# Handing three first-tile weight residuals of layer 0 to GpSimd and reordering the second tile of the first FFN group

A Trainium2 kernel in raw Bass, reviewed for correctness before it was run.

## The reference

~~~python
import jax, jax.numpy as jnp
from jax import lax
import numpy as np
D_MODEL = 1024
BATCH = 1
SEQ = 1024
DEPTH = 2
N_A_LAYERS = DEPTH // 2
N_B_LAYERS = DEPTH - N_A_LAYERS
POOL_WINDOWS = (2, 4, 8, 16)
N_POOL_GROUPS = len(POOL_WINDOWS)
POOL_GROUP = D_MODEL // N_POOL_GROUPS
HEAD_DIM = 64
N_HEADS = D_MODEL // HEAD_DIM
N_KV_HEADS = 4
GQA_GROUP = N_HEADS // N_KV_HEADS
WINDOW = 128
BLOCK = 128
ROPE_THETA = 10000.0
D_FF = ((8 * D_MODEL + 3 * 256 - 1) // (3 * 256)) * 256
PLE_DIM = 256
RMS_EPS = 1e-6
NEG_INF = -1e30
kernel_name = "yoco_pool_swa_sink_hybrid"
def rms_norm(x, g):
    xf = x.astype(jnp.float32)
    y = xf * lax.rsqrt(jnp.mean(xf * xf, axis=-1, keepdims=True) + RMS_EPS)
    return (y * g.astype(jnp.float32)).astype(x.dtype)
def rope_tables(seq):
    inv = 1.0 / (ROPE_THETA ** (jnp.arange(0, HEAD_DIM, 2, dtype=jnp.float32) / HEAD_DIM))
    ang = jnp.arange(seq, dtype=jnp.float32)[:, None] * inv[None, :]
    return jnp.cos(ang), jnp.sin(ang)
def apply_rope(x, cos, sin):
    xf = x.astype(jnp.float32)
    half = HEAD_DIM // 2
    x1, x2 = xf[..., :half], xf[..., half:]
    c = cos[None, :, None, :]
    s = sin[None, :, None, :]
    return jnp.concatenate([x1 * c - x2 * s, x2 * c + x1 * s], axis=-1).astype(x.dtype)
def multiscale_pool(x, w_pool, pool_scale):
    b, s, _ = x.shape
    xf = x.astype(jnp.float32).reshape(b, s, N_POOL_GROUPS, POOL_GROUP)
    cs = jnp.cumsum(xf, axis=1)
    t = jnp.arange(s)
    pooled = []
    for g, w in enumerate(POOL_WINDOWS):
        csg = cs[:, :, g]
        lower = jnp.concatenate([jnp.zeros((b, w, POOL_GROUP), jnp.float32), csg[:, :s - w]], axis=1)
        cnt = jnp.minimum(t + 1, w).astype(jnp.float32)[None, :, None]
        pooled.append((csg - lower) / cnt - xf[:, :, g])
    pooled = jnp.stack(pooled, axis=2).astype(x.dtype)
    y = jnp.einsum('bsgc,gcd->bsgd', pooled, w_pool).reshape(b, s, D_MODEL)
    return y * pool_scale
def sliding_window_sink_attention(q, k, v, sinks):
    b, s = q.shape[0], q.shape[1]
    nb = s // BLOCK
    qb = q.reshape(b, nb, BLOCK, N_KV_HEADS, GQA_GROUP, HEAD_DIM)
    def band(t):
        tb = t.reshape(b, nb, BLOCK, N_KV_HEADS, HEAD_DIM)
        prev = jnp.concatenate([jnp.zeros_like(tb[:, :1]), tb[:, :-1]], axis=1)
        return jnp.concatenate([prev, tb], axis=2)
    kb, vb = band(k), band(v)
    scores = jnp.einsum('bnqkgd,bnskd->bnkgqs', qb, kb).astype(jnp.float32) * (HEAD_DIM ** -0.5)
    blk = jnp.arange(nb)[:, None, None] * BLOCK
    qpos = blk + jnp.arange(BLOCK)[None, :, None]
    kpos = blk - BLOCK + jnp.arange(2 * BLOCK)[None, None, :]
    diff = qpos - kpos
    valid = (diff >= 0) & (diff < WINDOW) & (kpos >= 0)
    scores = jnp.where(valid[None, :, None, None], scores, NEG_INF)
    sink = sinks.astype(jnp.float32).reshape(N_KV_HEADS, GQA_GROUP)[None, None, :, :, None, None]
    sink = jnp.broadcast_to(sink, scores.shape[:-1] + (1,))
    probs = jax.nn.softmax(jnp.concatenate([scores, sink], axis=-1), axis=-1)[..., :-1]
    out = jnp.einsum('bnkgqs,bnskd->bnqkgd', probs.astype(v.dtype), vb)
    return out.reshape(b, s, N_HEADS * HEAD_DIM)
def swiglu(x, w_gate, w_up, w_down):
    return (jax.nn.silu(x @ w_gate) * (x @ w_up)) @ w_down
def setup_inputs(seed: int = 0) -> dict:
    key = jax.random.key(seed)
    ks = jax.random.split(key, 20)
    f32 = jnp.float32
    def nrm(k, shape, fan_in):
        return jax.random.normal(k, shape, f32) * (fan_in ** -0.5)
    def gain(k, shape):
        return 1.0 + 0.05 * jax.random.normal(k, shape, f32)
    return {
        "x": jax.random.normal(ks[0], (BATCH, SEQ, D_MODEL), f32),
        "p": jax.random.normal(ks[1], (DEPTH, BATCH, SEQ, PLE_DIM), f32),
        "mix_pre_g": gain(ks[2], (DEPTH, D_MODEL)),
        "mix_post_g": gain(ks[3], (DEPTH, D_MODEL)),
        "ffn_pre_g": gain(ks[4], (DEPTH, D_MODEL)),
        "ffn_post_g": gain(ks[5], (DEPTH, D_MODEL)),
        "pool_w": nrm(ks[6], (N_A_LAYERS, N_POOL_GROUPS, POOL_GROUP, POOL_GROUP), POOL_GROUP),
        "pool_scale": 1.0 + 0.1 * jax.random.normal(ks[7], (N_A_LAYERS, D_MODEL), f32),
        "kv_norm_g": gain(ks[8], (D_MODEL,)),
        "w_k": nrm(ks[9], (D_MODEL, N_KV_HEADS * HEAD_DIM), D_MODEL),
        "w_v": nrm(ks[10], (D_MODEL, N_KV_HEADS * HEAD_DIM), D_MODEL),
        "w_q": nrm(ks[11], (N_B_LAYERS, D_MODEL, N_HEADS * HEAD_DIM), D_MODEL),
        "w_o": nrm(ks[12], (N_B_LAYERS, N_HEADS * HEAD_DIM, D_MODEL), N_HEADS * HEAD_DIM),
        "sinks": 0.5 * jax.random.normal(ks[13], (N_B_LAYERS, N_HEADS), f32),
        "w_ff_gate": nrm(ks[14], (DEPTH, D_MODEL, D_FF), D_MODEL),
        "w_ff_up": nrm(ks[15], (DEPTH, D_MODEL, D_FF), D_MODEL),
        "w_ff_down": nrm(ks[16], (DEPTH, D_FF, D_MODEL), D_FF),
        "ple_norm_g": gain(ks[17], (DEPTH, D_MODEL)),
        "w_ple_gate": nrm(ks[18], (DEPTH, D_MODEL, D_MODEL), D_MODEL),
        "w_ple_proj": nrm(ks[19], (DEPTH, PLE_DIM, D_MODEL), PLE_DIM),
    }
def reference(x, p, mix_pre_g, mix_post_g, ffn_pre_g, ffn_post_g, pool_w, pool_scale,
              kv_norm_g, w_k, w_v, w_q, w_o, sinks, w_ff_gate, w_ff_up, w_ff_down,
              ple_norm_g, w_ple_gate, w_ple_proj):
    b, s, _ = x.shape
    cos, sin = rope_tables(s)
    h = x
    k_shared = None
    v_shared = None
    for i in range(DEPTH):
        hn = rms_norm(h, mix_pre_g[i])
        if i < N_A_LAYERS:
            m = multiscale_pool(hn, pool_w[i], pool_scale[i])
        else:
            j = i - N_A_LAYERS
            q = apply_rope((hn @ w_q[j]).reshape(b, s, N_HEADS, HEAD_DIM), cos, sin)
            m = sliding_window_sink_attention(q, k_shared, v_shared, sinks[j]) @ w_o[j]
        h = h + rms_norm(m, mix_post_g[i])
        f = swiglu(rms_norm(h, ffn_pre_g[i]), w_ff_gate[i], w_ff_up[i], w_ff_down[i])
        h = h + rms_norm(f, ffn_post_g[i])
        gate = jax.nn.sigmoid(rms_norm(h, ple_norm_g[i]) @ w_ple_gate[i])
        h = h + (p[i] @ w_ple_proj[i]) * gate
        if i == N_A_LAYERS - 1:
            hk = rms_norm(h, kv_norm_g)
            k_shared = apply_rope((hk @ w_k).reshape(b, s, N_KV_HEADS, HEAD_DIM), cos, sin)
            v_shared = (hk @ w_v).reshape(b, s, N_KV_HEADS, HEAD_DIM)
    return h
_drawn_inputs = setup_inputs
def setup_inputs(seed=0):
    import zlib
    import numpy as np
    out = dict(_drawn_inputs(seed))
    spreads = {}
    factors = {'sinks': 8.0, 'ple_norm_g': 6.444}
    for name, (base, spread) in spreads.items():
        noise = np.random.default_rng([zlib.crc32(name.encode()), seed]).standard_normal(out[name].shape)
        drawn = base * np.exp(spread * noise) if base else spread * noise
        out[name] = __import__('jax').numpy.asarray(drawn.astype(out[name].dtype))
    for name, factor in factors.items():
        out[name] = (out[name] * factor).astype(out[name].dtype)
    return out
~~~

## The kernel before

This version passed the check below.

Parts that the change does not touch are left out, as marked.

~~~python
from contextlib import ExitStack
import numpy as np
import concourse.bass as bass
from concourse import mybir
P = 128
F32 = mybir.dt.float32
F32R = mybir.dt.float32r
BF16 = mybir.dt.bfloat16
ALU = mybir.AluOpType
ACT = mybir.ActivationFunctionType
AX = mybir.AxisListType
D = 1024
SEQ = 1024
TILES = SEQ // P
PAIRS = TILES // 2
KD = D // P
HALF = 512
HEAD = 64
HEADS = D // HEAD
KV_HEADS = 4
GQA = HEADS // KV_HEADS
WINDOWS = (2, 4, 8, 16)
LONGEST = max(WINDOWS)
D_FF = 2816
GROUP = 256
GROUPS = D_FF // GROUP
PLE = 256
EPS = 1e-6
NEG = -2.0 ** 103
SLOTS = 6
ORDER = ("A11", "S3", "S2", "A12", "S1", "A22", "S4")
ORDER_FIRST = ("A11", "A12", "S3", "S2", "S1", "A22", "S4")
ORDER_LAST = ("A11", "S3", "S2", "A12", "A22", "S1", "S4")
def constants():
# ... lines 35 to 46 left out
    out = {
# ... lines 48 to 50 left out
        "turned_cos": np.tile(np.cos(turned_angle), (4, 1)) * HEAD ** -0.5,
        "turned_sin": np.tile(np.concatenate([-np.sin(turned_angle), np.sin(turned_angle)]), (2, 1)) * HEAD ** -0.5,
# ... lines 53 to 59 left out
def trunk(nc, I, out):
    ctx = ExitStack()
    with ctx:
        credited = []
        def sem(name):
            return ctx.enter_context(nc.semaphore(name))
# ... lines 66 to 84 left out
        def sb(name, shape, dt=F32):
            return ctx.enter_context(nc.sbuf_tensor(name, shape, dt))
        def region(name, elements, *uses):
            views = {}
            for use in uses:
                with ExitStack() as inner:
                    for n, shape, dt in use:
                        views[n] = inner.enter_context(nc.sbuf_tensor(n, shape, dt))
# ... lines 93 to 99 left out
        H_VIEWS = region("H_or_query_weights", TILES * D, [("H", [P, TILES * D], F32)],
                         weights("w_q0", [P, KD, GROUP]) + weights("w_q1", [P, KD, GROUP]))
        H = H_VIEWS["H"]
        KIB = 256
# ... lines 104 to 107 left out
        PIECES = [P, 4, 4, P]
        FORM = [P, 4, P]
        GAIN_VIEWS = region("gain_or_late_activations", D, [("gain", [P, D], F32)], [("act_late", [P, 2, HALF], F32)])
        gain, ACT_LATE = GAIN_VIEWS["gain"], GAIN_VIEWS["act_late"]
        Z = region("Z", 186 * KIB,
# ... lines 113 to 163 left out
        A = B = DD = E = Z
# ... lines 165 to 178 left out
        ps = ctx.enter_context(nc.psum_tensor("ps", [P, 8, HALF], F32))
        def banks(b, n=2):
            return ps[:, b:b + n, :].rearrange("p b c -> p (b c)")
        spill = nc.dram_tensor("residual_spill", (2, P, TILES * D), F32, kind="Internal").ap()
# ... lines 183 to 244 left out
        TURN = ("xn", "turned", "hi", "lo")
        MEAN = ("ssum", "mean", "rstd")
        POST = ("ssum2", "mean2", "rstd2", "scaled", "added")
        EMBED = ("p_hi", "p_lo")
        S = {}
# ... lines 250 to 257 left out
        h_back, q_tables = x_loaded[6:8]
        def moved(count):
            return 16 + 32 * count
        pool_gain_loaded = sem("pool_gain_loaded")
# ... lines 262 to 351 left out
        FN = {e: sem_c(f"ffn_norm_{e}") for e in ("ssum", "mean", "rstd", "xn", "turned", "hi", "lo", "raw")}
# ... lines 353 to 451 left out
        GAIN = {"ffn0": 1, "ple0": 2, "kv": 3, "q": 4, "ffn1": 5, "ple1": 6}
        POSTG = {"pool": 1, "ffn0": 2, "o": 3, "ffn1": 4}
        w_pool = (B["w_pool_hi"], B["w_pool_lo"])
        s_pool = S["pool"]
        def pool_band(pe, i, p):
# ... lines 457 to 462 left out
            for c in range(KD):
# ... lines 464 to 466 left out
                last = pe.matmul(o, pool_xn[p][:, c * P:(c + 1) * P], band[:, w, :], start=True, stop=first)
                if not first:
                    last = pe.matmul(o[:, 0:LONGEST], pool_xn[1 - p][:, c * P:(c + 1) * P], B["band_before"][:, w, :],
                                     start=False, stop=True)
# ... lines 471 to 480 left out
        def pool_normed(act, i, p):
            s = s_pool
            if p == 0:
                act.wait_ge(s["turned"][1], s.free("turned", i))
            elif not isinstance(i, int) or i > 0:
                act.wait_ge(s["turned"][0], s.done("turned", i))
            act.wait_ge(s["rstd"][p], s.done("rstd", i))
            act.activation(pool_xn[p][:, :], H[:, tile(i, p)], ACT.Copy, scale=rstd[p]).then_inc(s["xn"][p], 1)
        W = {n: (Z[f"{n.lower()}_hi"], Z[f"{n.lower()}_lo"]) for n in ORDER}
        X = {"A11": xb["b11"], "S3": xb["t3"], "S2": xb["t2"], "A12": xb["b21"], "S1": xb["t1"], "A22": xb["t4"],
             "S4": xb["b22"]}
        W_RAW = {n: Z[f"{n.lower()}_raw"] for n in ORDER + ("A21",)}
        m7, up0_last, act_late = Z["m7"], Z["up0_last"], ACT_LATE
        QUARTER = 2 * P
        ab_raw, ac_raw, s4_raw = Z["d_ab_raw"], Z["d_ac_raw"], Z["d_s4_raw"]
        def act_forms(place):
            ab, ac, s4 = [[Z[f"{place}_{x}_{part}"] for part in ("hi", "lo")] for x in ("ab", "ac", "s4")]
            return {"A11": [x[:, 0, :] for x in ab], "A12": [x[:, 1, :] for x in ab], "S2": [x[:, 2, :] for x in ab],
                    "A22": [x[:, 3, :] for x in ab], "S3": [x[:, 0, :] for x in ac], "S1": [x[:, 1, :] for x in ac],
                    "S4": [x[:, :] for x in s4]}
        DA, DA_LAST = act_forms("d"), act_forms("e")
        wd_hi, wd_lo, wd_raw = Z["wd_hi"], Z["wd_lo"], Z["wd_raw"]
        DB = {"A11": 0, "S3": 1, "A12": 2, "S4": 3, "S1": 4, "S2": 5, "A22": 6}
        DOWN = (("S3", 0, 7), ("A11", 0, 4), ("A11", 1, 3), ("S3", 1, 6), ("A12", 0, 4), ("S2", 0, 5), ("A12", 1, 3),
                ("S2", 1, 7), ("S1", 0, 5), ("A22", 0, 6), ("S1", 1, 7), ("S4", 0, 5), ("A22", 1, 3), ("S4", 1, 7))
        ADDS = (("S3", 0, 1, 0), ("S3", 0, 1, 1), ("S3", 1, 1, 0), ("S3", 1, 1, 1), ("A12", 0, 0, 0), ("A12", 1, 0, 0),
                ("S1", 0, 1, 1), ("A22", 0, 1, 0), ("S1", 1, 1, 1), ("S4", 0, 0, 1), ("A22", 1, 1, 0), ("S4", 1, 0, 1))
        F = {
            "product": sem_c("ffn_product_ready"), "copied": sem_c("ffn_bank_copied"),
            "form_loaded": {n: sem(f"ffn_loaded_{n.lower()}") for n in W_RAW},
            "form_sum": {e: sem_c(f"ffn_form_summed_{e}") for e in ("vector", "pool")},
            "form_hi": sem_c("ffn_form_hi_done"), "form": {e: sem_c(f"ffn_form_ready_{e}") for e in ("vector", "pool")},
            "wd_loaded": [sem(f"ffn_loaded_down{t}") for t in range(2)], "wd_sum": sem("ffn_down_form_summed"),
            "wd_hi": sem("ffn_down_hi_done"), "wd": sem("ffn_down_weights_ready"),
            "t_hi": sem("ffn_x_form_hi_done"), "t": sem("ffn_x_form_ready"),
            "silu": sem_c("ffn_silu_done"),
            "up0": sem_c("ffn_up0_done"), "up1": sem_c("ffn_up1_done"), "act": sem_c("ffn_act_done"),
            "late_sum": sem("ffn_last_form_summed"), "late_form": sem("ffn_last_form_ready"),
            "d_sum": sem("ffn_act_form_summed"), "d_hi": sem("ffn_act_form_hi_done"), "d_form": sem("ffn_act_form_ready"),
            "down": sem("ffn_down_product_ready"), "d_copied": sem("ffn_down_bank_copied"), "summed": sem("ffn_down_summed"),
            "spilled": sem("ffn_spilled"), "back": [sem(f"ffn_back_loaded{j}") for j in range(TILES)],
            "ssum2": sem("ffn_out_ssum"), "mean2": sem("ffn_out_mean"), "rstd2": sem("ffn_out_rstd"),
            "scaled": sem("ffn_out_scaled"),
        }
        PRODUCTS, SUMMED = len(DOWN), len(ADDS)
        SUMS = ("S3", "S1", "S2", "S4")
        def tau(L, g, t):
            return 2 * (GROUPS * L + g) + t
        def half_of(L, g, h):
            return 2 * (GROUPS * L + g) + h
        def is_first(g, t):
            return isinstance(g, int) and g == 0 and t == 0
        def is_last(g, t):
            return isinstance(g, int) and g == GROUPS - 1 and t == 1
        def following(g, t):
            return (g, 1) if t == 0 else (g + 1, 0)
        def preceding(g, t):
            return (g, 0) if t == 1 else (g - 1, 1)
        def nth(name, L, g, t):
            order = ORDER_FIRST if is_first(g, t) else ORDER_LAST if is_last(g, t) else ORDER
            return 1 + 7 * tau(L, g, t) + order.index(name) + 1
        def nth_hi(name, L, g, t):
            return 1 + 7 * tau(L, g, t) + (ORDER_FIRST if is_first(g, t) else ORDER).index(name) + 1
        def ready(name, L, g, t):
            early, late = ("A11", "S3", "S2"), ("A12", "S1", "A22", "S4")
            vector, pool = 1 + L * 7 * (GROUPS + 1), 1 + L * 7 * (GROUPS - 1)
            if is_first(g, t):
                return F["form"]["vector"], vector + ORDER_FIRST.index(name) + 1
            if t == 1:
                if name in early and not (isinstance(g, int) and g == 0):
                    return F["form"]["pool"], pool + 7 * g - 3 + early.index(name) + 1
                return F["form"]["vector"], vector + 7 * g + 7 + (early + late).index(name) + 1
            return ((F["form"]["vector"], vector + 7 * g + 7 + early.index(name) + 1) if name in early else
                    (F["form"]["pool"], pool + 7 * g - 7 + late.index(name) + 1))
        def summed(name, L, g, t):
            vector, pool = 1 + L * 4 * GROUPS, 1 + L * 4 * GROUPS
            if is_first(g, t):
                return F["form_sum"]["pool"], pool + SUMS.index(name) + 1
            if t == 1:
                if name != "S4" and not (isinstance(g, int) and g == 0):
                    return F["form_sum"]["pool"], pool + 4 * g + 1 + SUMS.index(name) + 1
                return F["form_sum"]["vector"], vector + 4 * g + SUMS.index(name) + 1
            return ((F["form_sum"]["vector"], vector + 4 * g + SUMS.index(name) + 1) if name != "S4" else
                    (F["form_sum"]["pool"], pool + 4 * g + 1))
        def nth_copy(c, L, g, t):
            return 1 + 3 * tau(L, g, t) + c + 1
        def nth_down(name, j, u):
            return PRODUCTS * (u + 1) + [x[:2] for x in DOWN].index((name, j)) + 1
        def nth_add(k, u):
            return SUMMED * (u + 1) + k + 1
        def ffn_load(sp, name, source, L, g, t):
            w = I["w_ff_gate" if source[1] == "1" else "w_ff_up"][L].rearrange("(k p) n -> p k n", p=P)
            k = 4 * (int(source[2]) - 1)
            sp.dma_start(W_RAW[name][:, :, :], w[:, k:k + 4, bass.ds(g * GROUP + t * P, P)]
                         ).then_inc(F["form_loaded"][name], 16)
# ... lines 576 to 583 left out
        def ffn_load_tile(sp, L, g, t):
            if not is_first(g, t):
                ffn_load_after(sp, "S4", "a12", L, g, t, preceding(g, t))
            if not is_last(g, t):
                n = following(g, t)
                ffn_load_after(sp, "A11", "a11", L, *n, (g, t))
                sp.wait_ge(*summed("S4", L, g, t))
                ffn_load(sp, "A21", "a21", L, *n)
                for name, source in (("S3", "a11"), ("S2", "a22"), ("A12", "a12"), ("S1", "a22")):
                    ffn_load_after(sp, name, source, L, *n, (g, t))
            if t == 0 and not is_first(g, t):
                ffn_load_down(sp, L, g)
            if not is_last(g, t):
                ffn_load_after(sp, "A22", "a22", L, *n, (g, t))
        def ffn_product(pe, name, L, g, t):
            bank = {"A11": 0, "A12": 0, "S2": 1, "S1": 1, "S4": 1, "A22": 2, "S3": 3}[name]
            fresh = name in ("A11", "S3")
            pe.wait_ge(*ready(name, L, g, t))
            for k in range(4):
                w, x = [y[:, k, :] for y in W[name]], [y[:, :, k, :] for y in X[name]]
                pe.matmul(ps[:, bank, :], w[0], x[0], start=fresh and k == 0, stop=False, skip_group_check=not fresh)
                pe.matmul(ps[:, bank, :], w[0], x[1], start=False, stop=False, skip_group_check=not fresh)
                last = pe.matmul(ps[:, bank, :], w[1], x[0], start=False, stop=k == 3, skip_group_check=not fresh)
            last.then_inc(F["product"], 1)
        def ffn_pe_prime(pe, form, *primed):
            for bank in primed:
                pe.matmul(ps[:, bank, :], W[form][0][:, 0, :], X[form][0][:, :, 0, :], start=True, stop=True)
# ... lines 611 to 613 left out
        def ffn_pe_first(pe, L):
            g, t, s = 0, 0, S[("pool", "o")[L]]
            pe.wait_ge(*ready("A11", L, g, t))
            if L == 1:
                pe.wait_ge(FN["ssum"], done(TILES * L + TILES - 2))
# ... lines 619 to 664 left out
        def ffn_pe_down(pe, L, g, h, beside, during=None):
            u, late = half_of(L, g, h), isinstance(g, int) and g == GROUPS - 1 and h == 1
            formed = (F["late_form"], 4 * L) if late else (F["d_form"], 4 * (u - L))
            for name, j, bank in DOWN:
# ... lines 669 to 680 left out
                if (name, j) in D_COPIED:
                    pe.wait_ge(F["d_copied"], 4 * u + 1 + D_COPIED.index((name, j)))
                if (name, j) == ("S4", 0):
                    pe.wait_ge(F["summed"], nth_add(6, u))
# ... lines 685 to 695 left out
        D_COPIED = (("A12", 0), ("A12", 1), ("S1", 0), ("S1", 1))
        def d_copy_first(act, L, g, h, j):
            u = half_of(L, g, h)
            act.wait_ge(F["down"], nth_down("A11", j, u))
            if j == 1:
                act.wait_ge(F["summed"], nth_add(1, u))
# ... lines 702 to 709 left out
        def d_his(act, L, g, h, batches=range(4)):
# ... lines 711 to 713 left out
            for b in batches:
# ... lines 715 to 725 left out
                if b == 3:
                    act.activation(s4[0][:, :], s4[1][:, :], ACT.Copy).then_inc(F["d_hi"], 1)
        def form_hi(act, name, L, g, t):
            if name in SUMS:
                act.wait_ge(*summed(name, L, g, t))
            else:
                act.wait_ge(F["form_loaded"][name], 16 * (tau(L, g, t) + 1))
            act.activation(W[name][0][:, :, :], form_raw(name), ACT.Copy).then_inc(F["form_hi"], 1)
        def form_raw(name):
            return W_RAW["A21" if name == "S2" else name][:, :, :]
        def wd_his(act, L, g, batches):
            r = GROUPS * L + g
            for b in batches:
                act.wait_ge(F["wd_sum"], 4 * r + (2, 2, 3, 4)[b])
                slots = slice(2 * b, min(2 * b + 2, 7))
                act.activation(wd_hi[:, slots, :], wd_raw[:, slots, :], ACT.Copy).then_inc(F["wd_hi"], 1)
        def gate_silu(act, L, g, t, h):
            n, r = tau(L, g, t), GROUPS * L + g
            act.wait_ge(F["product"], nth(("A12", "S4")[h], L, g, t))
            if h == 0:
                act.wait_ge(F["down"], nth_down(*(("S2", 1), ("A22", 1))[t], 2 * r - 1))
                act.activation(ab_raw[:, t:t + 3:2, :], quarters(ps[:, 0, :]), ACT.Silu).then_inc(F["silu"], 1)
            else:
                act.wait_ge(F["act"], 1 + 2 * n + 1)
                act.activation(m7[:, :], ps[:, 1, :], ACT.Silu).then_inc(F["silu"], 1)
        def copy_first(act, L, g, t):
            act.wait_ge(F["product"], nth("A11", L, g, t))
            act.wait_ge(F["silu"], 1 + 2 * tau(L, g, t))
            act.activation(ps[:, 1, :], ps[:, 0, :], ACT.Copy).then_inc(F["copied"], 1)
        def copy_m7(act, L, g, t):
            act.wait_ge(F["product"], nth("S3", L, g, t))
            act.wait_ge(F["act"], 1 + 2 * tau(L, g, t))
            act.activation(m7[:, :], ps[:, 3, :], ACT.Copy).then_inc(F["copied"], 1)
        def copy_u(act, L, g, t):
            act.wait_ge(F["product"], nth("S2", L, g, t))
            act.wait_ge(F["up0"], 1 + tau(L, g, t))
            act.activation(ps[:, 2, :], ps[:, 1, :], ACT.Copy).then_inc(F["copied"], 1)
        def first_hi(act, L):
            for name in ("S3", "S2", "S1"):
                form_hi(act, name, L, 0, 0)
        def ffn_act_first(act, L):
            g, t = 0, 0
            copy_first(act, L, g, t)
            if L == 0:
                first_hi(act, L)
# ... lines 771 to 782 left out
            t_hi(1, slice(0, 4))
            form_hi(act, "A22", L, g, t)
            copy_m7(act, L, g, t)
            t_hi(4, slice(0, 4))
            copy_u(act, L, g, t)
            form_hi(act, "S4", L, g, t)
            gate_silu(act, L, g, t, 0)
            n = following(g, t)
            for name in ("A11", "S3", "S2", "A12", "S1"):
                form_hi(act, name, L, *n)
        def ffn_act_tile(act, L, g):
            t, p, n, down = 0, preceding(g, 0), following(g, 0), g - 1
            gate_silu(act, L, *p, 1)
            form_hi(act, "S2", L, g, t)
            d_his(act, L, down, 0)
            copy_first(act, L, g, t)
            copy_m7(act, L, g, t)
            form_hi(act, "A12", L, g, t)
            for j in range(2):
                d_copy_first(act, L, down, 0, j)
            form_hi(act, "S1", L, g, t)
            for j in range(2):
                d_copy_u(act, L, down, 0, j)
            form_hi(act, "A22", L, g, t)
            form_hi(act, "S4", L, g, t)
            copy_u(act, L, g, t)
            d_his(act, L, down, 1)
            form_hi(act, "A11", L, *n)
            for j in range(2):
                d_copy_first(act, L, down, 1, j)
            form_hi(act, "S3", L, *n)
            for j in range(2):
                d_copy_u(act, L, down, 1, j)
            gate_silu(act, L, g, t, 0)
            for name in ("S2", "A12", "S1"):
                form_hi(act, name, L, *n)
        def ffn_act_second(act, L, g):
            t, p, n = 1, (g, 0), following(g, 1)
            gate_silu(act, L, *p, 1)
            wd_his(act, L, g, (0, 1))
            copy_first(act, L, g, t)
            form_hi(act, "A22", L, g, t)
            wd_his(act, L, g, (2, 3))
            copy_m7(act, L, g, t)
            form_hi(act, "S4", L, g, t)
            copy_u(act, L, g, t)
            if not is_last(g, t):
                form_hi(act, "A11", L, *n)
            gate_silu(act, L, g, t, 0)
            if not is_last(g, t):
                form_hi(act, "S3", L, *n)
        def form_sum(eng, name, L, g, t):
            other, op = {"S3": ("A21", ALU.subtract), "S1": ("A21", ALU.add), "S2": ("S3", ALU.subtract),
                         "S4": ("S2", ALU.subtract)}[name]
            eng.wait_ge(F["form_loaded"][name], 16 * (tau(L, g, t) + 1))
            if name == "S4":
                eng.wait_ge(*ready("S2", L, g, t))
            if other == "A21":
                eng.wait_ge(F["form_loaded"]["A21"], 16 * (tau(L, g, t) + 1))
            else:
                eng.wait_ge(*summed("S1" if name == "S2" else other, L, g, t))
            eng.tensor_tensor(form_raw(name), W_RAW[name][:, :, :], form_raw(other) if other != "A21" else
                               W_RAW["A21"][:, :, :], op).then_inc(summed(name, L, g, t)[0], 1)
        def ffn_pool_first(pool, L):
            for name in SUMS[:3]:
                form_sum(pool, name, L, 0, 0)
        def ffn_pool(pool, L, g):
            n = (g, 1)
            form_sum(pool, "S4", L, g, 0)
            for name in ("A12", "S1"):
                form_lo(pool, name, L, g, 0)
            form_sum(pool, "S3", L, *n)
            for name in ("A22", "S4"):
                form_lo(pool, name, L, g, 0)
            form_lo(pool, "A11", L, *n)
            form_sum(pool, "S1", L, *n)
            form_sum(pool, "S2", L, *n)
            for name in ("S3", "S2"):
                form_lo(pool, name, L, *n)
        def wd_sums(dve, L, g):
            r = GROUPS * L + g
            slot = [wd_raw[:, k, :] for k in range(7)]
# ... lines 865 to 871 left out
            dve.tensor_tensor(slot[6], slot[2], slot[5], ALU.subtract).then_inc(F["wd_sum"], 1)
        def wd_los(dve, L, g, batches):
            r = GROUPS * L + g
            for b in batches:
# ... lines 876 to 879 left out
                dve.tensor_tensor(wd_lo[:, slots, :], wd_raw[:, slots, :], wd_hi[:, slots, :].bitcast(F32), ALU.subtract
                                  ).then_inc(F["wd"], 1)
        def form_lo(eng, name, L, g, t):
            eng.wait_ge(F["form_hi"], nth_hi(name, L, g, t))
            if name == "S3":
                eng.wait_ge(*summed("S2", L, g, t))
            eng.tensor_tensor(W[name][1][:, :, :], form_raw(name), W[name][0][:, :, :].bitcast(F32),
                              ALU.subtract).then_inc(ready(name, L, g, t)[0], 1)
        def up_second_half(dve, L, g, t):
            dve.wait_ge(F["product"], nth("S1", L, g, t))
            dve.wait_ge(F["copied"], nth_copy(1, L, g, t))
# ... lines 891 to 894 left out
            dve.tensor_tensor(act_late[:, t, :], ps[:, 1, :], m7[:, :], ALU.add).then_inc(F["up1"], 1)
        def up_first_half(dve, L, g, t):
            dve.wait_ge(F["product"], nth("A22", L, g, t))
            dve.wait_ge(F["copied"], nth_copy(1, L, g, t))
            up0 = up0_last if is_last(g, t) else m7
            dve.tensor_tensor(up0[:, :], ps[:, 2, :], m7[:, :], ALU.add).then_inc(F["up0"], 1)
        def times_up(dve, L, g, t, h):
            n = tau(L, g, t)
            dve.wait_ge(F["silu"], 1 + 2 * n + h + 1)
# ... lines 904 to 907 left out
            else:
                a = act_late[:, t, :]
                dve.tensor_tensor(a, m7[:, :], a, ALU.mult).then_inc(F["act"], 1)
        def d_sums(eng, L, g, h, forms=range(4)):
            u, late = half_of(L, g, h), isinstance(g, int) and g == GROUPS - 1 and h == 1
            made, count = (F["late_sum"], 4 * L) if late else (F["d_sum"], 4 * (u - L))
# ... lines 914 to 919 left out
            for k in forms:
                if k == 0:
                    eng.wait_ge(F["act"], 1 + 2 * tau(L, g, 1) + h + 1)
                    if not late:
                        eng.wait_ge(F["down"], PRODUCTS * (u + 1))
                    eng.tensor_tensor(s3, a11, a21, ALU.subtract).then_inc(made, 1)
# ... lines 926 to 933 left out
        def d_los(eng, L, g, h):
            u, late = half_of(L, g, h), isinstance(g, int) and g == GROUPS - 1 and h == 1
            made, count = (F["late_sum"], 4 * L) if late else (F["d_sum"], 4 * (u - L))
            form = F["late_form" if late else "d_form"]
            ab, ac, s4 = [[Z[f"{'e' if late else 'd'}_{x}_{part}"] for part in ("hi", "lo", "raw")] for x in ("ab", "ac", "s4")]
            eng.wait_ge(made, count + 4)
            eng.wait_ge(F["d_hi"], 4 * u + 1)
            eng.tensor_tensor(ac[1][:, :, :], ac[2][:, :, :], ac[0][:, :, :].bitcast(F32), ALU.subtract).then_inc(form, 1)
            eng.wait_ge(F["d_hi"], 4 * u + 2)
            a1 = ab[2][:, 0:2, :] if h == 0 else act_late[:, :, 0:QUARTER]
            eng.tensor_tensor(ab[1][:, 0:2, :], a1, ab[0][:, 0:2, :].bitcast(F32), ALU.subtract).then_inc(form, 1)
            eng.wait_ge(F["d_hi"], 4 * u + 3)
            if h == 0:
                eng.tensor_tensor(ab[1][:, 2:4, :], ab[2][:, 2:4, :], ab[0][:, 2:4, :].bitcast(F32), ALU.subtract
                                  ).then_inc(form, 1)
            else:
                eng.tensor_tensor(ab[1][:, 2, :], ab[2][:, 2, :], ab[0][:, 2, :].bitcast(F32), ALU.subtract)
                eng.tensor_tensor(ab[1][:, 3, :], act_late[:, 1, QUARTER:], ab[0][:, 3, :].bitcast(F32), ALU.subtract
                                  ).then_inc(form, 1)
            eng.wait_ge(F["d_hi"], 4 * u + 4)
            eng.tensor_tensor(s4[1][:, :], s4[2][:, :], s4[0][:, :].bitcast(F32), ALU.subtract).then_inc(form, 1)
        def d_adds(dve, L, g, h, first_group=False, between=None):
            u, bank_of, begun = half_of(L, g, h), {x[:2]: x[2] for x in DOWN}, set()
            for k, (name, j, q, c) in enumerate(ADDS):
                dve.wait_ge(F["down"], nth_down(name, j, u))
                n = 4 * h + 2 * q + j
                dst, src = H[:, n * D + c * HALF:n * D + (c + 1) * HALF], ps[:, bank_of[name, j], :]
                if first_group and (n, c) not in begun:
                    begun.add((n, c))
                    dve.tensor_copy(dst, src).then_inc(F["summed"], 1)
                else:
                    dve.tensor_tensor(dst, dst, src, ALU.add).then_inc(F["summed"], 1)
                if between:
                    between(k)
        def ffn_dve_first(dve, L):
            g, t = 0, 0
            def t_lo(m, pieces, hi, step):
                dve.wait_ge(F["t_hi"], 6 * L + hi)
                dve.wait_ge(t_step, step)
                raw, (h, lo) = t_raw[m], xb[f"t{m}"]
                return dve.tensor_tensor(lo[:, pieces, :, :], raw[:, pieces, :, :], h[:, pieces, :, :].bitcast(F32),
                                         ALU.subtract)
            last = steps_of(L, TILES - 1)
            fn_lo(dve, L, PAIRS - 1, 0)
            fn_normed(dve, L, PAIRS - 1, 1)
            if L == 0:
                form_lo(dve, "S3", L, g, t)
            fn_fourth_form(dve, L, TILES - 2)
            t_lo(3, slice(0, 3), 1, last)
            dve.wait_ge(FN["hi"], done(TILES * L + TILES - 1))
            fn_two_forms(dve, L, TILES - 1)
            t_lo(3, slice(3, 4), 3, last + 1).then_inc(F["t"], 1)
            fn_second_form(dve, L, TILES - 1)
            fn_fourth_form(dve, L, TILES - 1)
            if L == 0:
                form_lo(dve, "S2", L, g, t)
            t_lo(2, slice(0, 4), 4, last + 4).then_inc(F["t"], 1)
            if L == 0:
                form_lo(dve, "S1", L, g, t)
            t_lo(1, slice(0, 4), 5, last + 4).then_inc(F["t"], 1)
            form_lo(dve, "A22", L, g, t)
            t_lo(4, slice(0, 4), 6, last + 4).then_inc(F["t"], 1)
            fn_b22_lo(dve, L, TILES - 1)
            form_lo(dve, "S4", L, g, t)
            n = following(g, t)
            form_lo(dve, "A11", L, *n)
            form_sum(dve, "S3", L, *n)
            up_second_half(dve, L, g, t)
            form_sum(dve, "S1", L, *n)
            form_sum(dve, "S2", L, *n)
            for name in ("S3", "S2"):
                form_lo(dve, name, L, *n)
            up_first_half(dve, L, g, t)
            times_up(dve, L, g, t, 0)
            for name in ("A12", "S1"):
                form_lo(dve, name, L, *n)
        def ffn_dve_tile(dve, L, g, first_group=False):
            t, p, n, down = 0, preceding(g, 0), following(g, 0), g - 1
            times_up(dve, L, *p, 1)
            d_los(dve, L, down, 0)
            form_lo(dve, "S2", L, g, t)
            if first_group:
                dve.wait_ge(F["spilled"], 16 * TILES * (L + 1))
            d_adds(dve, L, down, 0, first_group)
            d_sums(dve, L, down, 1)
            d_los(dve, L, down, 1)
            d_adds(dve, L, down, 1, first_group)
            up_second_half(dve, L, g, t)
            dve.wait_ge(*ready("S2", L, *n))
            for name in ("A12", "S1"):
                form_lo(dve, name, L, *n)
            up_first_half(dve, L, g, t)
            times_up(dve, L, g, t, 0)
        def ffn_dve_second(dve, L, g):
            t, p, n = 1, (g, 0), following(g, 1)
            wd_sums(dve, L, g)
            times_up(dve, L, *p, 1)
            form_lo(dve, "A22", L, g, t)
            wd_los(dve, L, g, (0, 1))
            form_sum(dve, "S4", L, g, t)
            wd_los(dve, L, g, (2, 3))
            form_lo(dve, "S4", L, g, t)
            if not is_last(g, t):
                form_lo(dve, "A11", L, *n)
                form_sum(dve, "S3", L, *n)
            if is_last(g, t):
                up_first_half(dve, L, g, t)
                times_up(dve, L, g, t, 0)
                d_sums(dve, L, g, 0, (0, 1))
                up_second_half(dve, L, g, t)
                d_sums(dve, L, g, 0, (2, 3))
                return
            up_second_half(dve, L, g, t)
            up_first_half(dve, L, g, t)
            times_up(dve, L, g, t, 0)
            form_sum(dve, "S1", L, *n)
            form_sum(dve, "S2", L, *n)
            form_lo(dve, "S3", L, *n)
            d_sums(dve, L, g, 0)
        def ffn_post_act(act, L, j):
            f, n0 = F, TILES * L
# ... lines 1055 to 1089 left out
        G = {
# ... lines 1091 to 1176 left out
        def kv_hi(act, i, p):
            if not isinstance(i, int) or i > 0:
                act.wait_ge(turned_moved[p], moved(i))
            slot_hi(act, s_kv, i, p)
        def kv_pe(pe, i, p):
# ... lines 1182 to 1230 left out
        Q_STEPS = [(2 * g + s, h) for g in range(KV_HEADS) for h in range(2) for s in range(2)]
        LAST_Q = len(Q_STEPS) - 1
# ... lines 1233 to 1238 left out
        def q_pe(pe, n):
# ... lines 1240 to 1243 left out
            if n in (0, 2):
                for p in range(2):
                    pe.wait_ge(turned_moved[p], moved(2 + 2 * h))
            if n in (2, 3):
                pe.wait_ge(k_copied[n - 2], done(PAIRS - 1))
# ... lines 1249 to 1296 left out
        STEPS_A = TILES * KV_HEADS
# ... lines 1298 to 1423 left out
        EARLY, CUT_AHEAD = 3, 6
# ... lines 1425 to 1472 left out
        def _(sp):
# ... lines 1474 to 1525 left out
            def ple_loads(L):
# ... lines 1527 to 1529 left out
                for k in range(SLOTS):
                    sp.wait_ge(F["product"], nth("A11" if (base + k) % SLOTS < 4 else "S3", L, *last))
                    load_unit(sp, base, k, rows(I["w_ple_gate"][L], k))
                sp.wait_ge(F["spilled"], 16 * TILES * (L + 1))
# ... lines 1534 to 1604 left out
                o_load(k)
            ffn_loads(1)
            ple_loads(1)
            o_t = out.rearrange("b (t p) d -> p (b t) d", p=P)
            for t in range(TILES):
                sp.wait_ge(ple_added[1], 1 + 2 * (t + 1))
                sp.dma_start(o_t[:, t, :], H[:, t * D:(t + 1) * D]).then_inc(stored, 16)
            sp.wait_ge(stored, 16 * TILES)
        @block.gpsimd
        def _(pool):
            for s in credited:
                pool.sem_inc(s, 1)
            pool.sem_inc(F["down"], PRODUCTS)
            pool.sem_inc(F["summed"], SUMMED)
            pool.memset(minus_half, -0.5).then_inc(consts_set, 1)
            pool.memset(eps, EPS).then_inc(consts_set, 1)
            pool.wait_ge(consts_set, 2)
            def rms(name):
                return lambda i, p: inv_rms(pool, S[name], i, p, ssum[p], mean[p], rstd[p])
            def rms_post(name):
                return lambda i, p: inv_rms(pool, S[name], i, p, ssum2[p], mean2[p], rstd2[p], ("ssum2", "mean2", "rstd2"))
            def fn(L):
                return lambda i, p: fn_rms(pool, L, i, p)
            def ffn(L):
                fn_rms(pool, L, PAIRS - 1, 1)
                form_sum(pool, SUMS[3], L, 0, 0)
                with pool.Fori(1, GROUPS - 1) as g:
                    ffn_pool(pool, L, g)
                ffn_pool(pool, L, GROUPS - 1)
                d_sums(pool, L, GROUPS - 1, 1)
                d_los(pool, L, GROUPS - 1, 1)
                ffn_post_rms(pool, L, 0)
                rms(f"ple{L}")(0, 0)
                ffn_post_rms(pool, L, 1)
                ffn_post_rms(pool, L, 2)
                rms(f"ple{L}")(0, 1)
            def post(L):
                return of_tile(lambda L, j: ffn_post_rms(pool, L, j), L)
            rms("pool")(0, 0)
            def first_sums(L):
                return at_last(lambda i, p: ffn_pool_first(pool, L))
            staggered(pool, [(3, rms("pool")), (0, first_sums(0)), (-1, fn(0)), (0, rms_post("pool"))],
                      tail=False, unrolled=True)
            ffn(0)
            staggered(pool, [(2, rms("ple0")), (3, post(0))], after=[(2, rms("kv"))], head=False, unrolled=True)
            for p in range(2):
                pool.wait_ge(S["ple0"]["used"][p], S["ple0"].done("used", PAIRS - 1))
            pool.memset(kT[:, 0, :, :], 0.0).then_inc(kv_zeroed, 1)
            pool.memset(V[:, 0, :], 0.0).then_inc(kv_zeroed, 1)
            staggered(pool, [(2, rms("kv"))], head=False)
# ... lines 1655 to 1667 left out
        def _(act):
# ... lines 1669 to 1672 left out
            def first_forms(L):
                return at_tile(TILES - 3, lambda i, p: [form_hi(act, n, L, 0, 0) for n in ("A11", "A12")])
            s = s_pool
            def pool_cut(i, p):
# ... lines 1677 to 2047 left out
_INS = ["x", "mix_pre_g", "mix_post_g", "ffn_pre_g", "ffn_post_g", "pool_w", "pool_scale", "kv_norm_g", "w_k", "w_v",
        "w_q", "w_o", "sinks", "w_ff_gate", "w_ff_up", "w_ff_down", "ple_norm_g", "w_ple_gate", "w_ple_proj"]
def kernel(**inputs):
# ... lines 2051 to 2059 left out
    I = {}
    for name, a in arrays.items():
        I[name] = nc.dram_tensor(f"in_{name}", a.shape, _mybir.dt.from_np(a.dtype), kind="ExternalInput").ap()
    out = nc.dram_tensor("out_0", (1, SEQ, D), F32, kind="ExternalOutput").ap()
# ... lines 2064 to 2067 left out
~~~

## The change

The Vector engine is the busiest engine while the first FFN tile of layer 0 starts up, so the low parts of weight forms S3, S2 and S1 move to GpSimd. `ready` is recounted so that every consumer still waits on the right engine's semaphore and value. GpSimd's S4 sum is held until three activation forms are finished. In group 0's second tile, the down-projection weight preparation is pushed behind the gate/up work that TensorE needs first.

~~~diff
--- before.py
+++ after.py
@@ -523,8 +523,9 @@
             "scaled": sem("ffn_out_scaled"),
         }
         PRODUCTS, SUMMED = len(DOWN), len(ADDS)
         SUMS = ("S3", "S1", "S2", "S4")
+        FIRST_BY_POOL = ("S3", "S2", "S1")
         def tau(L, g, t):
             return 2 * (GROUPS * L + g) + t
         def half_of(L, g, h):
             return 2 * (GROUPS * L + g) + h
@@ -542,11 +543,16 @@
         def nth_hi(name, L, g, t):
             return 1 + 7 * tau(L, g, t) + (ORDER_FIRST if is_first(g, t) else ORDER).index(name) + 1
         def ready(name, L, g, t):
             early, late = ("A11", "S3", "S2"), ("A12", "S1", "A22", "S4")
-            vector, pool = 1 + L * 7 * (GROUPS + 1), 1 + L * 7 * (GROUPS - 1)
+            moved = 3 if L == 0 else 0
+            vector, pool = 1 + L * (7 * (GROUPS + 1) - 3), 1 + L * (7 * (GROUPS - 1) + 3)
             if is_first(g, t):
-                return F["form"]["vector"], vector + ORDER_FIRST.index(name) + 1
+                if L == 0 and name in FIRST_BY_POOL:
+                    return F["form"]["pool"], pool + FIRST_BY_POOL.index(name) + 1
+                by_vector = [n for n in ORDER_FIRST if L == 1 or n not in FIRST_BY_POOL]
+                return F["form"]["vector"], vector + by_vector.index(name) + 1
+            vector, pool = vector - moved, pool + moved
             if t == 1:
                 if name in early and not (isinstance(g, int) and g == 0):
                     return F["form"]["pool"], pool + 7 * g - 3 + early.index(name) + 1
                 return F["form"]["vector"], vector + 7 * g + 7 + (early + late).index(name) + 1
@@ -818,8 +824,20 @@
                 form_hi(act, name, L, *n)
         def ffn_act_second(act, L, g):
             t, p, n = 1, (g, 0), following(g, 1)
             gate_silu(act, L, *p, 1)
+            if isinstance(g, int) and g == 0:
+                copy_first(act, L, g, t)
+                form_hi(act, "A22", L, g, t)
+                copy_m7(act, L, g, t)
+                form_hi(act, "S4", L, g, t)
+                wd_his(act, L, g, (0, 1))
+                copy_u(act, L, g, t)
+                form_hi(act, "A11", L, *n)
+                gate_silu(act, L, g, t, 0)
+                wd_his(act, L, g, (2, 3))
+                form_hi(act, "S3", L, *n)
+                return
             wd_his(act, L, g, (0, 1))
             copy_first(act, L, g, t)
             form_hi(act, "A22", L, g, t)
             wd_his(act, L, g, (2, 3))
@@ -975,22 +993,16 @@
                                          ALU.subtract)
             last = steps_of(L, TILES - 1)
             fn_lo(dve, L, PAIRS - 1, 0)
             fn_normed(dve, L, PAIRS - 1, 1)
-            if L == 0:
-                form_lo(dve, "S3", L, g, t)
             fn_fourth_form(dve, L, TILES - 2)
             t_lo(3, slice(0, 3), 1, last)
             dve.wait_ge(FN["hi"], done(TILES * L + TILES - 1))
             fn_two_forms(dve, L, TILES - 1)
             t_lo(3, slice(3, 4), 3, last + 1).then_inc(F["t"], 1)
             fn_second_form(dve, L, TILES - 1)
             fn_fourth_form(dve, L, TILES - 1)
-            if L == 0:
-                form_lo(dve, "S2", L, g, t)
             t_lo(2, slice(0, 4), 4, last + 4).then_inc(F["t"], 1)
-            if L == 0:
-                form_lo(dve, "S1", L, g, t)
             t_lo(1, slice(0, 4), 5, last + 4).then_inc(F["t"], 1)
             form_lo(dve, "A22", L, g, t)
             t_lo(4, slice(0, 4), 6, last + 4).then_inc(F["t"], 1)
             fn_b22_lo(dve, L, TILES - 1)
@@ -1025,8 +1037,26 @@
             up_first_half(dve, L, g, t)
             times_up(dve, L, g, t, 0)
         def ffn_dve_second(dve, L, g):
             t, p, n = 1, (g, 0), following(g, 1)
+            if isinstance(g, int) and g == 0:
+                times_up(dve, L, *p, 1)
+                form_lo(dve, "A22", L, g, t)
+                form_sum(dve, "S4", L, g, t)
+                form_lo(dve, "S4", L, g, t)
+                wd_sums(dve, L, g)
+                form_lo(dve, "A11", L, *n)
+                form_sum(dve, "S3", L, *n)
+                wd_los(dve, L, g, (0, 1))
+                up_second_half(dve, L, g, t)
+                up_first_half(dve, L, g, t)
+                times_up(dve, L, g, t, 0)
+                wd_los(dve, L, g, (2, 3))
+                form_sum(dve, "S1", L, *n)
+                form_sum(dve, "S2", L, *n)
+                form_lo(dve, "S3", L, *n)
+                d_sums(dve, L, g, 0)
+                return
             wd_sums(dve, L, g)
             times_up(dve, L, *p, 1)
             form_lo(dve, "A22", L, g, t)
             wd_los(dve, L, g, (0, 1))
@@ -1625,9 +1655,13 @@
                 return lambda i, p: inv_rms(pool, S[name], i, p, ssum2[p], mean2[p], rstd2[p], ("ssum2", "mean2", "rstd2"))
             def fn(L):
                 return lambda i, p: fn_rms(pool, L, i, p)
             def ffn(L):
+                if L == 0:
+                    for name in FIRST_BY_POOL:
+                        form_lo(pool, name, L, 0, 0)
                 fn_rms(pool, L, PAIRS - 1, 1)
+                pool.wait_ge(F["t"], 4 * L + 3)
                 form_sum(pool, SUMS[3], L, 0, 0)
                 with pool.Fori(1, GROUPS - 1) as g:
                     ffn_pool(pool, L, g)
                 ffn_pool(pool, L, GROUPS - 1)
~~~

## The check

The check is the build for the chip, then a run in the instruction-level simulator with its race detector on. The run must end, and the outputs must be finite and agree with the reference within bounds. The ways it can end:

A. it passes
B. a data race: two accesses to the same memory (SBUF, PSUM or DRAM) that nothing orders, a PSUM bank conflict among them
C. a semaphore race: a wait that different increments can meet, or an increment or clear that is not ordered with a wait and can change what the wait sees
D. deadlock or hang: instructions wait on each other for ever, whether the build finds the cycle, the simulator stops, or the run times out
E. NaN or inf turns up in an output or on the way
F. wrong values: finite, but they differ from the reference by more than the check allows
G. a read of memory that was never written or still holds another tile's data, or an access out of bounds
H. the build refuses the kernel: no space, an operand or instruction that the hardware rules do not allow, or a check of the builder such as low-precision accumulation
I. the chip stops the program with an error

## The review, before the run

**1. Deadlock through GpSimd's new order (least trusted place).** In layer 0, `form_lo(pool, name, L, 0, 0)` now runs before `fn_rms(pool, L, PAIRS - 1, 1)`.
- The first one waits for `form_hi` count 4. That comes from `first_hi`, which ScalarE runs after `copy_first`, which needs product A11 of tile (0,0).
- If TensorE or ScalarE needed token tile 7's normalisation before that point, the engines would wait in a ring.
- A11 uses `b11`, which appears to cover token tiles 0–3 only, and `ORDER_FIRST` puts A11 and A12 ahead of the forms that need tile 7.
- In layer 1, `ffn_pe_first` still waits for tile 6's `ssum` on entry, so it seems to start before tile 7 is transposed.
- Vector waits for `FN["hi"]` of tile 7 separately after `t_hi` number 1. That suggests ScalarE makes tile 7's high part after `first_hi`.
- `rms_post` of tile 7 should already be issued inside `staggered`.
- No cycle appears, though the middle of `ffn_pe_first` is not shown.

**2. Counts in `ready`.** Both semaphores start at 1.
- Layer 0, Vector: A11, A12, A22, S4 reach 2, 3, 4, 5. Tile (0,1) begins at 1−3+7+0+1 = 6. The layer total is 4+7+70 = 81 = 7·12−3.
- Layer 0, GpSimd: S3, S2, S1 reach 2, 3, 4. Group 1's A12 is 4+7−7+0+1 = 5. The layer total is 3+70 = 73 = 7·10+3.
- Layer 1 starts from 1+81 and 1+73 with `moved = 0`, and uses the full `ORDER_FIRST`.
- Issue order matches: A22 then S4 on Vector, `FIRST_BY_POOL` on GpSimd. Each semaphore keeps a single incrementing engine.
- The local `moved` shadows the function `moved`, but `ready` never calls that function.

**3. `pool.wait_ge(F["t"], 4 * L + 3)`.** The visible increments are t3, t2, t1, t4, four per layer with no credit, so the thresholds 3 and 7 mean t1. Vector reaches `t_lo(1, ...)` without the S4 sum. ScalarE's S4 high part comes after `t_hi(1, ...)`. No ring.

**4. Raw and split buffers.**
- GpSimd's low part of S3 waits for `summed("S2")` = 4, which its own earlier sums reach.
- The S4 sum waits for `ready("S2")`, now GpSimd's own 3. The A21 reload, which waits for `summed("S4")`, therefore follows the S2 low part's read.
- Products wait through `ready`, so later rewrites of the low buffers stay behind GpSimd's writes through TensorE.
- One open point is memory shared with the pool phase. The new writes no longer follow tile 7's `fn_normed`. They still follow product A11 and the same-form high writes, so TensorE's earlier reads are covered. Overlap with scratch of another engine cannot be excluded from the visible layout.

**5. Group 0, second tile.**
- ScalarE's high parts keep the order A22, S4, A11, S3, so `nth_hi` holds.
- Vector's form order (A22, S4, A11, S3) and sum order (S4, S3, S1, S2) are unchanged.
- Walk: `times_up` lets `copy_m7` pass. The S4 sum precedes its high part, then its low part. `wd_sums` precedes `wd_his(0, 1)`.
- `copy_u` needs product S2 and the previous `up0`, both available. The next A11 high part feeds Vector. `wd_los(0, 1)` follows its high parts.
- Products S1 and A22 need only `copy_u` and finished forms. `gate_silu` precedes `wd_his(2, 3)`, which Vector needs only after `times_up`. No cycle.
- All four `wd` batches still run, in order, before the next group's down products.
- The `wd` high and low writes move later, never earlier, so memory reuse is no worse.

**6. Remaining points.**
- PSUM: bank order and start flags are unchanged.
- Build: GpSimd already runs `form_lo` with the same SBUF shapes and dtypes, and no PSUM operand reaches it.
- Numerics: the same subtractions run on another engine. The Trainium skill's GPSIMD Engine Reference says ordinary elementwise work there is computed in fp32, and that Pool instructions do not order its cores against each other. The dependent steps here wait on semaphores.

A 0.75, B 0.08, C 0.02, D 0.10, E 0.01, F 0.02, G 0.01, H 0.01, I 0.00

Forecast: A.

## The result

The version passed the check. It also gave the right result on a Trainium2 chip.

## Which parts matter

Each of these was run through the same check:

- the change without its part at lines 546 to 548 (from `vector, pool = 1 + L * 7 * (GROUPS + 1), 1 + L * 7 * (GROUPS - 1)`) of the kernel before: passed the check
- the change without its part at lines 1029 to 1630 (from `wd_sums(dve, L, g)`) of the kernel before: deadlocked ("DeadlockException: Deadlock detected! / simulate(): machine quiescent with 29 timeline(s) still parked — deadlock: /   core 0 I-100: parked on SemWait { wait: SyncWait { sync_type: semaphore, id: 189, ant_name: Some("ffn_form_summed_pool"), wait_mode: sem_ge_imm, wait_value: Some(5), wait_reg: None }, receive_overhead_ns: 0 }")

## Why

The version holds because the three moved residuals keep one consistent account, GpSimd can reach every new wait, and the two engines of group 0's second tile were reordered together.

**The account in `ready`.** `form_lo` increments `ready(name, L, g, t)[0]`, and the products wait on `*ready(name, L, g, t)`. Producer and consumer therefore take the semaphore from the same function. The producer only adds one, so the value that the consumer waits for also rests on the order of issue.
- New numbers, layer 0: Vector gives A11, A12, A22, S4 the values 2 to 5. GpSimd gives S3, S2, S1 the values 2 to 4.
- Tile (0,1) goes on at 6 on Vector, and group 1's A12 at 5 on GpSimd. Layer 1 starts from 82 and 74.

The recount is not what makes the version pass. The run that kept the old lines 546 to 548 passed too. There the GpSimd `form_lo` calls increment the Vector semaphore, so two engines share it. The old total of seven still comes out, and the next tile still starts at 9.

Part of the order on that shared semaphore appears to come from elsewhere. Vector's A22 low part stands after `fn_normed(dve, L, PAIRS - 1, 1)`. If that call waits for tile 7's `rstd`, A22 follows GpSimd's `fn_rms`, which now stands after the three low parts. The body of `fn_normed` is left out, so this is not settled. Nor is what orders Vector's A12 before GpSimd's S3 there.

**GpSimd's low parts must exist before the S4 sum.** `form_sum` for S4 waits on `ready("S2", ...)`, now value 3 on GpSimd's own form semaphore, which starts at 1. In code order the `form_lo(pool, ...)` loop stands first, then `fn_rms`, then the wait on `F["t"]`, then the S4 sum, then the `Fori`.

The second run drops this loop along with the wait on `F["t"]` and the new Vector branch, while Vector's old low parts stay removed. Nothing then raises the count to 3 before the sum. The next GpSimd increments are in `ffn_pool`, after the sum in the same stream. So GpSimd cannot get past the S4 sum, whose increment is number 5 of `ffn_form_summed_pool`: 1 + 3 + 1. The deadlock message shows a wait for exactly that value. Both `form_hi` for S4 and the load queue's `sp.wait_ge(*summed("S4", L, g, t))` make such a wait. The message does not name the engine, but the code points to the load queue: ScalarE's `copy_m7` stands before its S4 high part and waits for product S3, whose low part is dropped too.

**GpSimd can reach its low parts.** The S3 low part needs high-part count 4 and S2's sum, count 4. The sums come from GpSimd's earlier `ffn_pool_first`. The high parts come from `first_hi`, after `copy_first` and product A11. The passing run shows that no ring closes here.

**ScalarE and Vector in tile (0,1).** ScalarE now places `form_hi(act, "S4", ...)` before `wd_his(act, L, g, (0, 1))`. Vector places `form_sum(dve, "S4", ...)` before `wd_sums` and `wd_los`, so each engine's producer comes first.

Changing ScalarE alone would likely make a ring. The old Vector order has `wd_los(dve, L, g, (0, 1))` before the S4 sum, and those low parts need the high parts of `wd_his`. ScalarE would have those behind its S4 wait. This was not run alone: the second run omits the new Vector branch, but it stops earlier, in the first tile.

**Buffers.** The A21 reload waits for `summed("S4")`. The S4 sum waits for S2's low part, a reader of that raw buffer, and reads the buffer itself. The order survives the move.

**Not settled.** No run removes only `pool.wait_ge(F["t"], 4 * L + 3)`. Its values 3 and 7 are reachable, but whether it is needed for memory order or only places the work in time is open. The new `ffn_act_second` branch was not removed alone either.

## On a chip

This version also gave the right result on a Trainium2 chip, so the pass was not confined to the simulator. One point to check for a chip is whether a GpSimd instruction sees what a different core wrote in the instruction before: the Trainium skill's GPSIMD Engine Reference says the cores are not synchronised between instructions. The dependent steps here are elementwise and wait on semaphores, as the code shows.

## The review in hindsight

The forecast was right. Two steps decided it. The first was the count: GpSimd "reach 2, 3, 4", and the S4 sum waits for "GpSimd's own 3". That is the link whose absence stopped the second run, at sum value 5. The second was the walk of the second tile, with "The S4 sum precedes its high part" and "`wd_sums` precedes `wd_his(0, 1)`".

There is one real gap. The ring search in point 1 asks whether "TensorE or ScalarE needed token tile 7's normalisation", but it looks at Vector only at the wait for `FN["hi"]`, not at the earlier `fn_normed`. `fn_normed(dve, L, PAIRS - 1, 1)` apparently needs the `rstd` that GpSimd now computes after its three low parts. Vector may therefore stall there, and its earlier work had to be enough for product A11 and `first_hi`. The printed order in `ffn_dve_first` made that question visible. It did not alter the outcome.

Point 2 notes that each semaphore keeps a single incrementing engine. After the starting credit that is true of the change, and it makes the count easy to trust. The first run passed without it, which does not show that sharing a semaphore is safe in general.

## What to carry to other kernels

When work moves from one engine to another, find the first wait on the new engine that needs its result, and check that the moved work stands before it in that engine's own stream. Removing the old producer without adding the new one left the count short here, and the run deadlocked. One function that names the semaphore for producer and consumer keeps the two on the same semaphore, but check the value it returns against the order in which the increments are issued. Where two engines add to one semaphore, as in the run with the old numbering, also find what orders their increments: that run passed, and the printed code does not fully show why. Judge a reordering on two engines as a pair, with the walk done on both streams.
